# A change to a kernel

A Trainium2 kernel in raw Bass. Each change is traced through the code before it is run; then its result is given, and at the end why.

## The inputs

From the reference program:

~~~python
D_MODEL = 1024
BATCH = 1
SEQ = 512
DEPTH = 2
DEC_BATCH = 1
DEC_SEQ = 32
PAST_LEN = 256
CHUNK = 64
D_MIX = D_MODEL
D_POOL = D_MIX // 4
POOL_WINDOWS = (2, 4, 8, 16)
POOL_GROUP = D_POOL // len(POOL_WINDOWS)
POOL_HIST = max(POOL_WINDOWS) - 1
D_CONF = (D_MIX - D_POOL) // 2
CONF_WIDTH = 31
D_SC = D_MIX - D_POOL - D_CONF
SC_WIDTH = 3
D_IN = D_POOL + 2 * D_CONF + 3 * D_SC
PEER_HEADS = 8
PEER_NKEYS = 128
PEER_EXPERTS = PEER_NKEYS * PEER_NKEYS
PEER_TOPK = 16
PEER_DKEY = 128
PEER_DHALF = PEER_DKEY // 2
PEER_BLOCK = 128
EPS = 1e-6
kernel_name = 'hybrid_pool_conformer_shortconv_peer_step'
_drawn_inputs = setup_inputs
def setup_inputs(seed: int = 0) -> dict:
    key = jax.random.key(seed)
    ks = jax.random.split(key, 24)
    def nrm(k, shape, scale):
        return jax.random.normal(k, shape, jnp.float32) * scale
    return {
        'x_prompt': nrm(ks[0], (BATCH, SEQ, D_MODEL), 1.0),
        'x_sample': nrm(ks[1], (DEC_BATCH, DEC_SEQ, D_MODEL), 1.0),
        'state_pool': nrm(ks[2], (DEPTH, DEC_BATCH, POOL_HIST, D_POOL), 1.0),
        'state_dwconv': nrm(ks[3], (DEPTH, DEC_BATCH, CONF_WIDTH - 1, D_CONF), 0.5),
        'state_shortconv': nrm(ks[4], (DEPTH, DEC_BATCH, SC_WIDTH - 1, D_SC), 1.0),
        'g_mix': 1.0 + nrm(ks[5], (DEPTH, D_MODEL), 0.02),
        'w_in': nrm(ks[6], (DEPTH, D_MODEL, D_IN), D_MODEL ** -0.5),
        'w_pool': nrm(ks[7], (DEPTH, len(POOL_WINDOWS), POOL_GROUP, POOL_GROUP), POOL_GROUP ** -0.5),
        'pool_scale': 1.0 + nrm(ks[8], (DEPTH, D_POOL), 0.02),
        'w_dw': nrm(ks[9], (DEPTH, CONF_WIDTH, D_CONF), CONF_WIDTH ** -0.5),
        'b_dw': nrm(ks[10], (DEPTH, D_CONF), 0.02),
        'ln_g': 1.0 + nrm(ks[11], (DEPTH, D_CONF), 0.02),
        'ln_b': nrm(ks[12], (DEPTH, D_CONF), 0.02),
        'w_sc': nrm(ks[13], (DEPTH, SC_WIDTH, D_SC), SC_WIDTH ** -0.5),
        'w_out': nrm(ks[14], (DEPTH, D_MIX, D_MODEL), D_MIX ** -0.5),
        'g_ffn': 1.0 + nrm(ks[15], (DEPTH, D_MODEL), 0.02),
        'w_q': nrm(ks[16], (DEPTH, D_MODEL, PEER_HEADS * PEER_DKEY), D_MODEL ** -0.5),
        'sub_keys': nrm(ks[17], (DEPTH, PEER_HEADS, 2, PEER_NKEYS, PEER_DHALF), PEER_DHALF ** -0.5),
        'expert_u': nrm(ks[18], (DEPTH, PEER_EXPERTS, D_MODEL), D_MODEL ** -0.5),
        'expert_v': nrm(ks[19], (DEPTH, PEER_EXPERTS, D_MODEL), PEER_HEADS ** -0.5),
        'g_final': 1.0 + nrm(ks[20], (D_MODEL,), 0.02),
    }
def setup_inputs(seed=0):
    import zlib
    import numpy as np
    out = dict(_drawn_inputs(seed))
    spreads = {}
    factors = {'ln_b': 2.804, 'g_final': 2.953}
    for name, (base, spread) in spreads.items():
        noise = np.random.default_rng([zlib.crc32(name.encode()), seed]).standard_normal(out[name].shape)
        drawn = base * np.exp(spread * noise) if base else spread * noise
        out[name] = __import__('jax').numpy.asarray(drawn.astype(out[name].dtype))
    for name, factor in factors.items():
        out[name] = (out[name] * factor).astype(out[name].dtype)
    return out
~~~

## The kernel

This version passes the check below. Parts that the changes do not touch are left out, as marked.

~~~python
import math
from contextlib import ExitStack
import concourse.bass as bass
from concourse import mybir
ALU = mybir.AluOpType
ACT = mybir.ActivationFunctionType
AX = mybir.AxisListType
F32 = mybir.dt.float32
U32 = mybir.dt.uint32
I32 = mybir.dt.int32
P = 128
RING = 13
GROUP = 8
TICKS = 42
EPS = 1e-6
LOWEST = -3.0e38
NORM, NORM_ROWS, TURN_X, HT_SET, PROJ_A, PROJ_B, GATE_SIGMOID, HISTORY, GLU = 0, 1, 2, 3, 4, 6, 6, 6, 7
CONV, PROJ_C, POOLING, SH_COPY, POOL_MIX, POOL_KEEP, SHORT, MEAN, CENTRE = 8, 8, 9, 9, 10, 11, 12, 12, 13
OUT_A, OUT_B, SQUARE, VAR, SCALE, SILU, REPEAT, OUT_C, STATES, X1 = 13, 14, 14, 15, 16, 17, 18, 18, 19, 19
STD2, NORM2, TURN_X1, HT2_SET, QUERY, SCORES, ROUTE, FINISH, LOAD_X = 20, 21, 22, 23, 24, 26, 27, 39, 24
# ... lines 21 to 40 left out
def build(nc, A, O):
    DEPTH, D = A["g_mix"].shape
    SEQ, LS = A["x_prompt"].shape[1], A["x_sample"].shape[1]
    DP, DC, DSC = A["state_pool"].shape[3], A["state_dwconv"].shape[3], A["state_shortconv"].shape[3]
    HP, HC, HS = A["state_pool"].shape[2], A["state_dwconv"].shape[2], A["state_shortconv"].shape[2]
    NE = A["expert_u"].shape[1]
    HEADS, NK, DH = A["sub_keys"].shape[1], A["sub_keys"].shape[3], A["sub_keys"].shape[4]
    TOPK = 16
    KPICK = HEADS * TOPK
    DC8 = D // P
    CP, CC, CS = DP // P, DC // P, DSC // P
    D_IN = DP + 2 * DC + 3 * DSC
    WINDOWS = (2, 4, 8, 16)
    TILES = SEQ // P + 1
    ITEMS = len(ORDER)
    COPIES = P // LS
    SPICK = KPICK // COPIES
# ... lines 58 to 69 left out
        return COPIES if is_sample(m) else 1
    def outputs_state(m):
        return ORDER[m][1] >= TILES - 2
    def state_count(m):
# ... lines 74 to 79 stand in the diff
        if not t0 <= tick < t1:
            return range(0)
        whole = sum(weight[t0:t1])
        return range(*(lo + math.floor((hi - lo) * sum(weight[t0:t]) / whole + 1e-9) for t in (tick, tick + 1)))
# ... lines 84 to 90 left out
        both = [((i + 0.5) / len(part), p, key) for p, part in enumerate((some, others)) for i, key in enumerate(part)]
        return [key for _, _, key in sorted(both)]
    FETCHES = [key for n in range(ITEMS + 1) for tick in range(TICKS) for key in merged(u_at(n, tick), v_at(n, tick))]
    AT = {key: i for i, key in enumerate(FETCHES)}
    assert len(AT) == sum(picks(v) + width(v) for v in range(ITEMS))
    def landed(engine, key):
        engine.wait_ge(s_row[AT[key] % RING], 16 * (AT[key] // RING + 1))
    def done(engine, key):
        engine.wait_ge(s_free[AT[key] % RING], AT[key] // RING + 1)
# ... lines 100 to 105 left out
    GROUPS = [(v, g) for v in range(ITEMS) for g in range(width(v) // GROUP)]
    def groups_at(n, tick):
        after = v_at(n, tick + 1) if tick + 1 < TICKS else v_at(n + 1, 0)
# ... lines 109 to 125 left out
    with ExitStack() as ctx:
# ... lines 127 to 130 left out
        def sem(name):
            return ctx.enter_context(nc.semaphore(name))
        w_in = sb("w_in_sb", [P, DC8, D_IN])
        w_out = sb("w_out_sb", [P, DC8, D])
        w_q = sb("w_q_sb", [P, DC8, D])
        keys = sb("keys", [P, HEADS, NK])
        rows = sb("rows", [P, RING, D])
        xb = sb("x_mix", [P, D])
        x_out = sb("x_out", [P, D])
        hT = sb("hT", [P, DC8, P])
# ... lines 141 to 143 left out
        zbuf = sb("zbuf", [P, CC, HC + P])
        ubuf = sb("ubuf", [P, CP, HP + P])
# ... lines 146 to 155 left out
        ident = sb("ident", [P, P])
# ... lines 157 to 160 left out
        chan = sb("chan", [P, DEPTH, CC, HC + 1 + 3 + HS + 1])
        gain = sb("gain", [P, DEPTH, 2 * DC8 + CP])
# ... lines 163 to 167 left out
        keys_1 = nc.dram_tensor("keys_1", [P, HEADS * NK], F32).ap()
        NCH = HC + 1 + 3 + HS + 1
        TAP, BIAS, LNG, LNB, STAP = 0, HC + 1, HC + 2, HC + 3, HC + 4
        upper = work[:, 0:1024]
        zc = work[:, 0:384].rearrange("p (c t) -> p c t", c=CC)
        sig = work[:, 384:768].rearrange("p (c t) -> p c t", c=CC)
        lnstd = work[:, 384:512]
        win_a = work[:, 384:384 + CP * (HP + P)].rearrange("p (c t) -> p c t", c=CP)
        win_b = work[:, 672:672 + CP * (HP + P)].rearrange("p (c t) -> p c t", c=CP)
# ... lines 177 to 182 stand in the diff
        tv = work[:, 1024:1088].rearrange("p (h q k) -> p h q k", h=2, q=2)
        ti = work[:, 1088:1152].bitcast(U32).rearrange("p (h q k) -> p h q k", h=2, q=2)
        tif = work[:, 1152:1216].rearrange("p (h q k) -> p h q k", h=2, q=2)
# ... lines 186 to 190 left out
        psA, psB, psH, acc = ps("psA"), ps("psB"), ps("psH"), ps("acc")
        def tri(ap):
            return ap.rearrange("p (c t) -> p c t", t=P)
        p_u, p_val, p_gate = tri(psB[:, 0:256]), tri(psB[:, 256:640]), tri(psB[:, 640:1024])
        p_sh, p_sb = tri(psA[:, 0:384]), tri(psA[:, 384:768])
# ... lines 196 to 201 stand in the diff
        STATE_CHUNKS = [(ubuf, c, HP) for c in range(CP)] + [(zbuf, c, HC) for c in range(CC)] + \
# ... lines 203 to 209 stand in the diff
        s_wpz = sem("w_pool_cleared")
        s_wp = sem("w_pool_loaded")
        s_kld = sem("keys_loaded")
        s_ktT = sem("keys_turned")
        s_kset = sem("keys_set")
        s_k1 = sem("second_keys_copied")
        s_k1st = sem("second_keys_stored")
        s_k1ld = sem("second_keys_loaded")
        s_win = [sem(f"w_in_loaded_{j}") for j in range(4)]
        s_wout = sem("w_out_loaded")
        s_wq = sem("w_q_loaded")
        s_pA = sem("first_projection_made")
# ... lines 222 to 224 left out
        s_qry = sem("queries_made")
        s_sc2 = sem("last_scores_made")
# ... lines 227 to 234 left out
        s_hT = sem("hT_set")
        s_sig = sem("gate_sigmoid")
        s_z = sem("glu_set")
# ... lines 238 to 247 left out
        s_yp = sem("yT_pool_set")
        s_yb = sem("yT_conf_set")
        s_yc = sem("yT_short_set")
# ... lines 251 to 260 left out
        s_hT2 = sem("ffn_hT_set")
        s_h = sem("h_turned_back")
        s_qT = sem("queries_copied")
        s_sc = sem("first_scores_made")
# ... lines 265 to 288 left out
        def x_source(m):
# ... lines 290 to 293 left out
            return A["x_prompt"][0, m * P:(m + 1) * P, :]
        def x_loads(m):
            return 16 * sum(loads(i) for i in range(m + 1))
        def final_column(v):
            return 4 + 2 * (5, 6, 7, 8, 9).index(v)
        @block.sync
# ... lines 300 to 314 stand in the diff
                                 A["w_in"][l, 2 * j * P:(2 * j + 2) * P, :].rearrange("(c p) n -> p c n", p=P))\
                        .then_inc(s_win[j], 16)
            def load_w_out(l):
                sp.dma_start(w_out[:, :, :], A["w_out"][l].rearrange("(c p) n -> p c n", p=P)).then_inc(s_wout, 16)
            def load_w_q(l):
                sp.dma_start(w_q[:, :, :], A["w_q"][l].rearrange("(c p) n -> p c n", p=P)).then_inc(s_wq, 16)
            def load_keys():
                for l in range(DEPTH):
                    sp.dma_start(rows[:, 2 + l, :].rearrange("p (h q d) -> p h q d", h=HEADS, q=2),
                                 A["sub_keys"][l].rearrange("h q n d -> n h q d")).then_inc(s_kld, 16)
            def load_w_pool(l):
                sp.wait_ge(s_wpz, 1)
                for g in range(len(WINDOWS)):
                    r = 64 * (g % 2)
                    sp.dma_start(w_pool[r:r + 64, g // 2, r:r + 64], A["w_pool"][l, g]).then_inc(s_wp, 16)
# ... lines 330 to 338 left out
            def load_states(m):
                l = layer(m)
                sp.wait_ge(s_idsT, m)
                sp.dma_start(upper[0:HP, 0:DP], A["state_pool"][l, 0]).then_inc(s_hst, 16)
                sp.dma_start(upper[0:HC, DP:DP + DC], A["state_dwconv"][l, 0]).then_inc(s_hst, 16)
                sp.dma_start(upper[0:HS, DP + DC:D], A["state_shortconv"][l, 0]).then_inc(s_hst, 16)
            def store_states(m):
                l, o = layer(m), "sample" if is_sample(m) else "prompt"
                sp.wait_ge(s_nsc, state_count(m))
                sp.dma_start(O["new_pool_" + o][l, 0], upper[0:HP, 0:DP]).then_inc(s_nso, 16)
                sp.dma_start(O["new_dwconv_" + o][l, 0], upper[0:HC, DP:DP + DC]).then_inc(s_nso, 16)
                sp.dma_start(O["new_shortconv_" + o][l, 0], upper[0:HS, DP + DC:D]).then_inc(s_nso, 16)
# ... lines 351 to 359 stand in the diff
                    sp.wait_ge(s_x1, m + 1)
# ... lines 361 to 366 stand in the diff
                        sp.wait_ge(s_xost, 16 * i)
                    else:
                        sp.wait_ge(s_k1st, 16)
                    sp.wait_ge(s_xst, 16 * (v + 1))
                    sp.dma_start(x_out[0:width(v), :], x_mid[rows_of(v), :]).then_inc(s_xo, 16)
                for i, v in sums_at(n, tick):
                    if X_PLAN[i][0] == "sum":
                        sp.wait_ge(s_yend, v + 1)
                        sp.dma_start(x_mid[rows_of(v), :], x_out[0:width(v), :]).then_inc(s_xost, 16)
                for i, v in norms_at(n, tick):
# ... lines 377 to 379 left out
                    sp.dma_start(dst, x_out[0:width(v), :]).then_inc(s_xost, 16)
                if n == SWITCH:
                    before = sum(layer(m) == 0 for m in range(ITEMS))
                    if tick == SWITCH_W_IN:
                        sp.wait_ge(s_pC, before)
                        load_w_in(1)
                        sp.wait_ge(s_ya, before)
                        load_w_pool(1)
                    if tick == SWITCH_W_OUT:
# ... lines 389 to 395 stand in the diff
                        sp.dma_start(keys[:, :, :].rearrange("p h n -> p (h n)"), keys_1).then_inc(s_k1ld, 16)
                if (n, tick) == (ITEMS - 1, 1):
                    sp.wait_ge(s_xst, 16 * ITEMS)
                    sp.wait_ge(s_xn2, ITEMS)
                    sp.dma_start(xb[:, :], A["g_final"].rearrange("(a d) -> a d", a=1).partition_broadcast(P))\
# ... lines 401 to 407 stand in the diff
            load_w_q(0)
            for tick in range(TICKS):
                mixer(0, tick)
            for n in range(ITEMS + 2):
                for tick in range(TICKS):
# ... lines 413 to 419 left out
        def _(pool):
            nc.gpsimd.memset(w_pool[:, :, :], 0.0).then_inc(s_wpz, 1)
            nc.gpsimd.memset(ident[:, :], 0.0).then_inc(s_const, 1)
# ... lines 423 to 426 left out
            for at, (kind, m, i) in enumerate(FETCHES):
                j = at % RING
                if kind == "u":
                    if is_sample(m) and i == 0:
                        pool.wait_ge(s_ids, 4 * m + 4)
                    elif i % SPICK == 0:
                        pool.wait_ge(s_ids, 4 * m + i // SPICK + 1)
                    table, index = eu, ids[:, i:i + 1]
                else:
                    if i == 0:
# ... lines 437 to 442 stand in the diff
                                             in_offset=bass.IndirectOffsetOnAxis(ap=index, axis=0))\
                    .then_inc(s_row[j], 16)
        @block.scalar
        def _(act):
            steps = [0]
            def step(ins):
                ins.then_inc(act_step, 1)
                steps[0] += 1
            def settle():
                act.wait_ge(act_step, steps[0])
            def rms_std(src, junk, out, n, done):
                step(nc.scalar.activation(junk, src, ACT.Square, accum_out=stat[0:n, out:out + 1]))
                settle()
                nc.scalar.activation(stat[0:n, out + 1:out + 2], stat[0:n, out:out + 1], ACT.Sqrt,
                                     bias=eps[0:n, :], scale=1.0 / D).then_inc(done, 1)
            def norm_rows(m, col, inverted, done):
# ... lines 459 to 461 left out
                nc.scalar.activation(xn, xb[:, :], ACT.Copy, scale=stat[:, col + 1:col + 2]).then_inc(done, 1)
            def keep_keys():
                act.wait_ge(s_ktT, 1)
                nc.scalar.copy(keys[:, :, :].rearrange("p h n -> p (h n)"), acc[:, :]).then_inc(s_kset, 1)
                nc.scalar.copy(x_out[:, :], psH[:, :]).then_inc(s_k1, 1)
            def mixer(m, tick):
                l = layer(m)
# ... lines 469 to 477 stand in the diff
                    norm_rows(m, 0, s_inv1, s_xn)
                if tick == GATE_SIGMOID:
                    act.wait_ge(s_pA, m + 1)
                    nc.scalar.activation(sig[:, :, 0:L], p_gate[:, :, 0:L], ACT.Sigmoid).then_inc(s_sig, 1)
                if tick == SH_COPY:
                    act.wait_ge(s_pC, m + 1)
                    nc.scalar.copy(shc[:, :, 0:L], p_sh[:, :, 0:L]).then_inc(s_sh, 1)
                if tick == POOL_KEEP:
                    act.wait_ge(s_ya, m + 1)
                    for c in range(CP):
                        step(nc.scalar.activation(yT[:, c, 0:L], p_ya[:, c, 0:L], ACT.Copy,
                                                  scale=gain[:, l, 2 * DC8 + c:2 * DC8 + c + 1]))
# ... lines 490 to 497 stand in the diff
                    act.wait_ge(s_var, m + 1)
                    nc.scalar.activation(lnstd[:, 0:L], p_var[:, 0:L], ACT.Sqrt, bias=eps[:, :],
                                         scale=1.0 / DC).then_inc(s_lstd, 1)
                if tick == SILU:
                    act.wait_ge(s_xhat, m + 1)
                    for c in range(CC):
                        step(nc.scalar.activation(yT[:, CP + c, 0:L], zc[:, c, 0:L], ACT.Silu,
                                                  bias=chan[:, l, c, LNB:LNB + 1], scale=chan[:, l, c, LNG:LNG + 1]))
                    settle()
                    act.sem_inc(s_yb, 1)
                if tick == STD2:
                    act.wait_ge(s_x1, m + 1)
                    rms_std(xb[:, :], psA[:, :], 2, P, s_std2)
# ... lines 511 to 517 stand in the diff
                        nc.scalar.copy(qT[:, 4 * q:4 * q + 4, :], tri(psB[:, 512 * q:512 * q + 512]))\
                            .then_inc(s_qT, 1)
                if tick == FINISH:
                    act.wait_ge(s_e, m + 1)
# ... lines 522 to 526 left out
            def keep_coefficients(n):
                act.wait_ge(s_cturn, n + 1)
                nc.scalar.copy(coefT[:, n % 2, 0:width(n)], psH[:, 0:width(n)]).then_inc(s_cT, 1)
            def lay_out(v, g):
                k = GROUPS.index((v, g))
                act.wait_ge(s_cT, v + 1)
                if k >= 2:
                    u, before = GROUPS[k - 2]
                    done(act, ("v", u, GROUP * (before + 1) - 1))
                dst, src = laid[:, k % 2 * GROUP:(k % 2 + 1) * GROUP], coefT[:, v % 2, :]
                if is_sample(v):
                    src = src[:, g * GROUP:(g + 1) * GROUP]
                else:
                    dst = dst.rearrange("p (b a) -> p b a", a=4)
                    src = src.rearrange("p (a b) -> p b a", a=4)[:, g * GROUP // 4:(g + 1) * GROUP // 4, :]
                nc.scalar.copy(dst, src).then_inc(s_strip, 1)
            def final_std(i, v):
                n = width(v)
                if X_PLAN[i][0] == "both":
                    act.wait_ge(s_yend, v + 1)
# ... lines 547 to 555 stand in the diff
                        gelu_of(v)
                    for v in ended(n, tick, TURN):
                        keep_coefficients(v)
                    for i, v in norms_at(n, tick):
                        final_std(i, v)
                    if n + 1 < ITEMS:
                        mixer(n + 1, tick)
                    for v, g in groups_at(n, tick):
                        lay_out(v, g)
        @block.tensor
        def _(pe):
            def turn(out, in_, n=P):
# ... lines 568 to 585 stand in the diff
                last.then_inc(s_ktT, 1)
            def project_out(m, c, start, stop):
                pe.wait_ge(s_wout, 16 * (layer(m) + 1))
                for half in (0, 512):
                    last = nc.tensor.matmul(psA[:, half:half + 512], yT[:, c, :], w_out[:, c, half:half + 512],
                                            start=start, stop=stop)
                if stop:
                    last.then_inc(s_mix, 1)
            def project(m, dst, first, k):
                pe.wait_ge(s_win[k // 2], 16 * (layer(m) + 1))
                for c in range(DC8):
                    o = first + c * P
                    last = nc.tensor.matmul(dst[:, c * P:c * P + width(m)], w_in[:, k, o:o + P], hT[:, k, 0:width(m)],
                                            start=k == 0 and c % 4 == 0, stop=k == DC8 - 1, skip_group_check=True)
                return last
            def mixer(m, tick):
                l = layer(m)
                L = width(m)
                if tick == NORM:
                    if is_sample(m):
                        pe.wait_ge(s_hst, 48 * samples(m))
                        for i, (_, _, n) in enumerate(STATE_CHUNKS):
                            last = turn(psB[:, i * 32:i * 32 + n], upper[0:n, i * P:(i + 1) * P], n)
                        last.then_inc(s_hstT, 1)
                if tick == TURN_X:
                    pe.wait_ge(s_xn, m + 1)
                    for c in range(DC8):
                        last = turn(psA[:, c * P:(c + 1) * P], xn[:, c * P:(c + 1) * P])
# ... lines 614 to 618 left out
                for first, dst, o, made in ((PROJ_A, psB, 0, s_pA), (PROJ_B, psA, D, s_pB)):
                    if tick in (first, first + 1):
                        for k in range(4 * (tick - first), 4 * (tick - first) + 4):
                            last = project(m, dst, o, k)
                            if k < DC8 - 1:
                                yield
                        if tick == first + 1:
                            last.then_inc(made, 1)
                if tick == PROJ_C:
                    pe.wait_ge(s_z, m + 1)
                    for k in range(DC8):
                        last = nc.tensor.matmul(p_sc2[:, 0, 0:L], w_in[:, k, 2 * D:D_IN], hT[:, k, 0:L],
                                                start=k == 0, stop=k == DC8 - 1)
                    last.then_inc(s_pC, 1)
                if tick == POOL_MIX:
                    pe.wait_ge(s_wp, 16 * (l + 1) * len(WINDOWS))
                    pe.wait_ge(s_pd, m + 1)
                    for c in range(CP):
                        last = nc.tensor.matmul(p_ya[:, c, 0:L], w_pool[:, c, :], pdif[:, c, 0:L],
# ... lines 638 to 645 stand in the diff
                        last = nc.tensor.matmul(p_mean[:, 0:L], ones[:, :], zc[:, c, 0:L],
                                                start=c == 0, stop=c == CC - 1)
                    last.then_inc(s_mean, 1)
                if tick == OUT_A:
                    pe.wait_ge(s_yc, m + 1)
                    project_out(m, 0, True, False)
# ... lines 652 to 657 left out
                if tick == VAR:
                    pe.wait_ge(s_sq, m + 1)
                    for c in range(CC):
                        last = nc.tensor.matmul(p_var[:, 0:L], ones[:, :], sig[:, c, 0:L],
                                                start=c == 0, stop=c == CC - 1)
                    last.then_inc(s_var, 1)
# ... lines 664 to 680 left out
                if tick == TURN_X1:
# ... lines 682 to 684 left out
                    for c in range(DC8):
                        last = turn(psB[:, c * P:(c + 1) * P], xn[:, c * P:(c + 1) * P])
                    last.then_inc(s_t2, 1)
                if tick in (QUERY, QUERY + 1):
                    if tick == QUERY:
                        pe.wait_ge(s_hT2, m + 1)
                        pe.wait_ge(s_wq, 16 * (l + 1))
                    for k in range(4 * (tick - QUERY), 4 * (tick - QUERY) + 4):
                        for h in range(HEADS):
                            last = nc.tensor.matmul(psB[:, h * P:(h + 1) * P], w_q[:, k, h * P:(h + 1) * P], hT[:, k, :],
                                                    start=k == 0 and h % 4 == 0, stop=k == DC8 - 1,
                                                    skip_group_check=True)
                        if k < DC8 - 1:
                            yield
                    if tick == QUERY + 1:
                        last.then_inc(s_qry, 1)
                if tick == SCORES:
                    if l == 0:
                        pe.wait_ge(s_kset, 1)
                    else:
# ... lines 705 to 711 stand in the diff
                                o = 512 * half + NK * (h % 4)
                                last = nc.tensor.matmul(dst[:, o:o + NK], qT[r, h, :], keys[r, h, :],
                                                        start=True, stop=True)
                        last.then_inc(made, 1)
                if tick == FINISH:
                    pe.wait_ge(s_idf, m + 1)
                    turn(psA[:, 0:L], idf[0:L, :], L).then_inc(s_iT, 1)
            def turn_h(n):
                if n:
                    pe.wait_ge(s_cT, n)
                pe.wait_ge(s_hT2, n + 1)
                for c in range(DC8):
                    last = turn(psH[:, c * P:(c + 1) * P], hT[:, c, :])
                last.then_inc(s_h, 1)
            def turn_coefficients(n):
                pe.wait_ge(s_coef, n + 1)
                if is_sample(n):
                    for q in range(COPIES):
                        r = slice(q * LS, (q + 1) * LS)
                        last = nc.tensor.matmul(psH[r, 0:LS], coef[r, 0:SPICK], ident[r, r], start=True, stop=True)
                else:
                    last = turn(psH[:, 0:P], coef[:, :])
                last.then_inc(s_cturn, 1)
            def add_tokens(some):
                for half in (0, 512):
                    for _, v, i in some:
                        at = AT["v", v, i]
# ... lines 739 to 746 left out
                        first = (k % 2 * GROUP + i % GROUP + 1) * LS - 1 - b
                        last = nc.tensor.matmul(acc[LS * a:LS * (a + 1), half:half + 512], strip[:, first:first + LS],
                                                rows[:, at % RING, half:half + 512], start=b == 0, stop=b == LS - 1,
# ... lines 750 to 762 stand in the diff
                        turn_coefficients(v)
                    if tick == TURN_H and n + 1 < ITEMS:
                        turn_h(n + 1)
                    tokens = v_at(n, tick)
                    some = 2 if u_at(n, tick) else 4
# ... lines 768 to 775 left out
        def _(dve):
            steps = [0]
            def step(ins):
                ins.then_inc(dve_step, 1)
                steps[0] += 1
            def settle(back=0):
                if steps[0] > back:
                    dve.wait_ge(dve_step, steps[0] - back)
# ... lines 784 to 786 left out
            def consts():
# ... lines 788 to 791 left out
                dve.sem_inc(s_ones, 1)
                dve.wait_ge(s_const, 3)
                chain(nc.vector.tensor_copy(iota_f[:, :], iota_i[:, :]))
                for g, w in enumerate(WINDOWS):
                    r = slice(64 * (g % 2), 64 * (g % 2) + 64)
                    step(nc.vector.tensor_scalar(rcnt[r, g // 2, :], iota_f[r, 0:TOPK], 1.0, float(w),
# ... lines 798 to 812 stand in the diff
                return nc.vector.tensor_tensor(
                    hT[:, :, :], ps_src[:, :].rearrange("p (c t) -> p c t", t=P),
# ... lines 815 to 827 stand in the diff
                        else:
                            step(nc.vector.scalar_tensor_tensor(out=zc[:, c, 0:L], in0=z, scalar=w,
                                                                in1=zc[:, c, 0:L], op0=ALU.mult, op1=ALU.add))
            def histories(m):
                for buf, h in ((zbuf, HC), (ubuf, HP), (mbuf, HS)):
                    if first_tile(m):
                        chain(nc.vector.memset(buf[:, :, 0:h], 0.0))
                    elif not is_sample(m):
                        chain(nc.vector.tensor_copy(buf[:, :, 0:h], buf[:, :, P:P + h]))
                yield
            def pool_windows(m):
                L = width(m)
# ... lines 840 to 891 left out
            def top16(some):
                back = len(some) - 1
                n = 512 // len(some)
                rest = [left[:, i * n:i * n + values.shape[-1]] for i, (values, _, _) in enumerate(some)]
                for values, out_v, _ in some:
                    step(nc.vector.max(out_v[:, 0:8], values))
                for values, out_v, out_i in some:
                    settle(back)
                    step(nc.vector.max_index(out_i[:, 0:8], out_v[:, 0:8], values))
                yield
                for (values, out_v, _), r in zip(some, rest):
                    step(nc.vector.match_replace(r, out_v[:, 0:8], values, LOWEST))
                yield
                for (_, out_v, _), r in zip(some, rest):
                    settle(back)
                    step(nc.vector.max(out_v[:, 8:16], r))
                for (_, out_v, out_i), r in zip(some, rest):
                    settle(back)
                    step(nc.vector.max_index(out_i[:, 8:16], out_v[:, 8:16], r))
                settle()
# ... lines 912 to 923 stand in the diff
                    step(nc.vector.tensor_tensor(
                        cand[:, h, :, :], tv[:, h, 0, :].unsqueeze(2).to_broadcast([P, TOPK, TOPK]),
                        tv[:, h, 1, :].unsqueeze(1).to_broadcast([P, TOPK, TOPK]), ALU.add))
                settle()
                yield from top16([(cand[:, h, :, :].rearrange("p a b -> p (a b)"),
# ... lines 929 to 988 left out
            def mixer(m, tick):
                l, L = layer(m), width(m)
# ... lines 991 to 993 left out
                if tick == HT_SET:
                    if is_sample(m):
# ... lines 996 to 998 left out
                        step(nc.vector.tensor_copy(zbuf[:, :, 0:HC], ph[:, CP:CP + CC, 0:HC]))
                        step(nc.vector.tensor_copy(mbuf[:, :, 0:HS], ph[:, CP + CC:DC8, 0:HS]))
                        settle()
                        dve.sem_inc(s_hist, 1)
                        yield
# ... lines 1004 to 1012 stand in the diff
                    dve.sem_inc(s_z, 1)
                if tick == POOLING:
                    yield from pool_windows(m)
                    yield
# ... lines 1017 to 1022 stand in the diff
                    yield from short_conv(m)
                if tick == CENTRE:
                    dve.wait_ge(s_mean, m + 1)
                    nc.vector.scalar_tensor_tensor(
                        out=zc[:, :, 0:L], in0=p_mean[:, 0:L].unsqueeze(1).to_broadcast([P, CC, L]),
                        scalar=-1.0 / DC, in1=zc[:, :, 0:L], op0=ALU.mult, op1=ALU.add).then_inc(s_d, 1)
# ... lines 1029 to 1034 left out
                if tick == REPEAT and is_sample(m):
# ... lines 1036 to 1038 left out
                    dve.sem_inc(s_yr, 1)
# ... lines 1040 to 1069 left out
            def take_row(n, r):
# ... lines 1071 to 1074 left out
                nc.vector.tensor_tensor_reduce(rows[:, j, :], rows[:, j, :], psH[:, :], 1.0, 0.0,
                                               ALU.mult, ALU.add, dots[:, r:r + 1]).then_inc(s_free[j], 1)
            def take_sums(i, v):
# ... lines 1078 to 1080 left out
                nc.vector.tensor_tensor(x_out[0:n, :], acc[0:n, :], x_out[0:n, :], ALU.add).then_inc(s_yend, 1)
            def final_norm(v):
                n, col = width(v), final_column(v)
                dve.wait_ge(s_gfin, 16)
                dve.wait_ge(s_fstd, NORMS.index(v) + 1)
                chain(invert_std(col, n))
# ... lines 1087 to 1093 stand in the diff
                for tick in range(TICKS):
                    for i, v in sums_at(n, tick):
                        take_sums(i, v)
# ... lines 1097 to 1112 left out
def kernel(**inputs):
# ... lines 1114 to 1119 left out
    for name in _INS:
        a = _np.ascontiguousarray(inputs[name])
        arrays[f"in_{name}"] = a
        ins[name] = nc.dram_tensor(f"in_{name}", a.shape, _mybir.dt.from_np(a.dtype), kind="ExternalInput").ap()
# ... lines 1124 to 1126 left out
    for _ in range(2):
# ... lines 1128 to 1134 left out
~~~

## The check

Each version is built for the chip and then run in the instruction-level simulator with its race detector on. The run must end, and the outputs must be finite and agree with the reference within bounds. A version can fail by a data race, a semaphore race, a deadlock, NaN or inf, wrong values, a read of memory that it has not written, or a refusal by the build. The simulator fills memory that was never written with NaN and refuses most reads of bytes that still belong to an earlier tile. The race detector takes semaphore waits and drains, with what follows from them, as order. Queue order serves between TensorE's matmuls and transposes, except in the row-tile case below; on another engine it does not order a compute instruction's write after an earlier compute instruction's read, whatever the distance. It also counts as data races, when nothing orders them, two engines on one PSUM bank and 32-partition quadrant, reads included; two matmuls from different row tiles of one tiling mode into one bank and quadrant; and two Pool instructions in which different Q7 cores both read or both write the same 16 partitions, the cores being counted from each operand's start partition. A wait on an engine's compute instruction covers its earlier compute instructions. Most reads of SBUF or PSUM bytes last written under another tensor's name are refused, padding included.

## Change 1, to the kernel above

~~~diff
--- before.py
+++ after.py
@@ -74,6 +74,10 @@
         return sum(outputs_state(i) for i in range(m + 1))
     def samples(m):
         return sum(is_sample(i) for i in range(m + 1))
+    def queried(m):
+        return m + HEADS // 2
+    def copied(m, q):
+        return 2 * m + 3 + q
     def above(m):
         return ORDER.index((layer(m) - 1, ORDER[m][1]))
     def share(weight, t0, t1, lo, hi, tick):
@@ -177,6 +181,8 @@
         pdif = work[:, 960:1216].rearrange("p (c t) -> p c t", c=CP)
         shc = yT[:, CP + CC:DC8, :]
         qT = work[:, 0:1024].rearrange("p (h t) -> p h t", t=P)
+        prod = rows[:, 5:9, :].rearrange("p r d -> p (r d)")[:, 0:(HC + 1) * P].rearrange("p (k t) -> p k t", t=P)
+        qT0 = rows[:, RING - 1, :].rearrange("p (h t) -> p h t", t=P)
         cand = work[:, 0:512].rearrange("p (h a b) -> p h a b", h=2, a=TOPK)
         left = work[:, 512:1024]
         onehot = [work[:, o:o + 512].rearrange("p (h s m) -> p h s m", h=2, s=TOPK) for o in (0, 512)]
@@ -196,6 +202,11 @@
         p_sc01, p_sc2 = tri(psA[:, 768:1024]), tri(psB[:, 0:128])
         p_mean, p_var = psB[:, 768:896], psB[:, 896:1024]
         p_ya = tri(psB[:, 512:768])
+        q0 = [tri(ps[:, o:o + 256]) for ps in (psB, psH) for o in (0, 512)]
+        def scores0(pair, h, half):
+            o = 512 * (pair % 2) + 256 * half + NK * h
+            return (psA, psB)[pair // 2][:, o:o + NK]
+        p_u0, p_c2 = tri(acc[:, 0:256]), acc[:, 512:640]
         TAPS = HC // CONV_TICKS + 1
         def taps_of(tick):
             return range(TAPS * (tick - CONV), min(TAPS * (tick - CONV + 1), HC + 1))
@@ -203,7 +214,13 @@
                        [(mbuf, c, HS) for c in range(CS)]
         s_const = sem("consts_made")
         s_ones = sem("vector_consts_made")
-        s_prm = sem("params_loaded")
+        s_prm = sem("taps_loaded")
+        s_gn = sem("gains_loaded")
+        s_gnT = sem("gains_turned")
+        s_gnS = sem("gains_stored")
+        s_u0 = sem("first_u_made")
+        s_p2 = sem("first_tap_products_made")
+        s_c2 = sem("first_tap_sums_made")
         s_prmT = sem("params_turned")
         s_prmS = sem("params_stored")
         s_gfin = sem("g_final_loaded")
@@ -300,15 +317,16 @@
         def _(sp):
             def load_params():
                 for l in range(DEPTH):
+                    for name, r, n in (("g_mix", 0, DC8), ("g_ffn", DC8, DC8), ("pool_scale", 2 * DC8, CP)):
+                        sp.dma_start(rows[r:r + n, 1, l * P:(l + 1) * P],
+                                     A[name][l].rearrange("(c p) -> c p", p=P)).then_inc(s_gn, 16)
+                for l in range(DEPTH):
                     taps = rows[0:NCH, 0, l * DC:(l + 1) * DC]
                     sp.dma_start(taps[TAP:TAP + HC + 1, :], A["w_dw"][l]).then_inc(s_prm, 16)
                     sp.dma_start(taps[BIAS:BIAS + 1, :], A["b_dw"][l:l + 1, :]).then_inc(s_prm, 16)
                     sp.dma_start(taps[LNG:LNG + 1, :], A["ln_g"][l:l + 1, :]).then_inc(s_prm, 16)
                     sp.dma_start(taps[LNB:LNB + 1, :], A["ln_b"][l:l + 1, :]).then_inc(s_prm, 16)
                     sp.dma_start(taps[STAP:NCH, :], A["w_sc"][l]).then_inc(s_prm, 16)
-                    for name, r, n in (("g_mix", 0, DC8), ("g_ffn", DC8, DC8), ("pool_scale", 2 * DC8, CP)):
-                        sp.dma_start(rows[r:r + n, 1, l * P:(l + 1) * P],
-                                     A[name][l].rearrange("(c p) -> c p", p=P)).then_inc(s_prm, 16)
             def load_w_in(l):
                 for j in range(4):
                     sp.dma_start(w_in[:, 2 * j:2 * j + 2, :],
@@ -351,9 +369,6 @@
             def mixer(m, tick):
                 if tick == 0 and is_sample(m):
                     load_states(m)
-                if m == 0 and tick == SQUARE:
-                    sp.wait_ge(s_k1, 1)
-                    sp.dma_start(keys_1, x_out[:, :]).then_inc(s_k1st, 16)
                 if tick == STD2 and outputs_state(m):
                     store_states(m)
                 if tick == X1:
@@ -361,6 +376,9 @@
                     sp.dma_start(x_mid[rows_of(m), :], xb[0:width(m), :]).then_inc(s_xst, 16)
                 if tick == LOAD_X and m + 1 < ITEMS:
                     load_x(m + 1)
+                if tick == LOAD_X and m == 0:
+                    sp.wait_ge(s_k1, 1)
+                    sp.dma_start(keys_1, x_out[:, :]).then_inc(s_k1st, 16)
             def edges(n, tick):
                 for i, v in loads_at(n, tick):
                     if i:
@@ -389,7 +407,7 @@
                         sp.wait_ge(s_mix, before)
                         load_w_out(1)
                     if tick == SWITCH_W_Q:
-                        sp.wait_ge(s_qry, before)
+                        sp.wait_ge(s_qry, queried(before - 1))
                         load_w_q(1)
                         sp.wait_ge(s_sc2, before)
                         sp.wait_ge(s_k1st, 16)
@@ -401,7 +419,6 @@
                         .then_inc(s_gfin, 16)
             load_x(0)
             load_params()
-            load_w_in(0)
             load_keys()
             load_w_pool(0)
             load_w_out(0)
@@ -437,6 +454,8 @@
                         pool.wait_ge(s_idsT, m + 1)
                     a, b = place(m, i)
                     table, index = ev, idsT[:, m % 2, LS * a + b:LS * a + b + 1]
+                if at == RING - 1:
+                    pool.wait_ge(s_sc2, 1)
                 if at >= RING:
                     pool.wait_ge(s_free[j], at // RING)
                 nc.gpsimd.indirect_dma_start(out=rows[:, j, :], out_offset=None, in_=table[:, :],
@@ -469,9 +488,7 @@
                 L = width(m)
                 if tick == NORM:
                     act.wait_ge(s_x, x_loads(m))
-                    if m == 0:
-                        act.wait_ge(s_prmS, 2)
-                    else:
+                    if m:
                         act.wait_ge(s_idsT, m)
                     rms_std(xb[:, :], psA[:, :], 0, P, s_std1)
                 if tick == NORM_ROWS:
@@ -490,8 +507,6 @@
                     settle()
                     act.sem_inc(s_yp, 1)
                 if tick == SQUARE:
-                    if m == 0:
-                        keep_keys()
                     act.wait_ge(s_d, m + 1)
                     nc.scalar.activation(sig[:, :, 0:L], zc[:, :, 0:L], ACT.Square).then_inc(s_sq, 1)
                 if tick == VAR:
@@ -511,7 +526,7 @@
                 if tick == NORM2:
                     norm_rows(m, 2, s_inv2, s_xn2)
                 if tick == SCORES:
-                    act.wait_ge(s_qry, m + 1)
+                    act.wait_ge(s_qry, queried(m))
                     if outputs_state(m):
                         act.wait_ge(s_nso, 48 * state_count(m))
                     for q in range(2):
@@ -547,9 +562,31 @@
                 else:
                     act.wait_ge(s_xo, 16 * (i + 1))
                 rms_std(x_out[0:n, :], work[0:n, 0:D], final_column(v), n, s_fstd)
+            def first_products():
+                act.wait_ge(s_z, 1)
+                for k in range(HC + 1):
+                    step(nc.scalar.activation(prod[:, k, :], zbuf[:, CC - 1, k:k + P], ACT.Copy,
+                                              scale=chan[:, 0, CC - 1, k:k + 1]))
+                settle()
+                act.sem_inc(s_p2, 1)
+            def first_queries():
+                for pair in range(HEADS // 2):
+                    act.wait_ge(s_qry, pair + 1)
+                    nc.scalar.copy(qT0[:, 2 * pair:2 * pair + 2, :], q0[pair])\
+                        .then_inc(s_qT, 1)
+            for j in range(4):
+                act.dma_start(w_in[:, 2 * j:2 * j + 2, :],
+                              A["w_in"][0, 2 * j * P:(2 * j + 2) * P, :].rearrange("(c p) n -> p c n", p=P))\
+                    .then_inc(s_win[j], 16)
             act.wait_ge(s_ones, 1)
-            for tick in range(TICKS):
+            for tick in range(SCORES):
                 mixer(0, tick)
+                if tick == GATE_SIGMOID:
+                    first_products()
+                if tick == NORM2:
+                    keep_keys()
+            first_queries()
+            mixer(0, FINISH)
             for n in range(ITEMS + 2):
                 for tick in range(TICKS):
                     for v in ended(n, tick, GELU):
@@ -568,18 +605,21 @@
                 return nc.tensor.transpose(out, in_, ident[0:n, 0:n])
             def params():
                 pe.wait_ge(s_const, 3)
-                pe.wait_ge(s_prm, 16 * 8 * DEPTH)
+                pe.wait_ge(s_gn, 16 * 3 * DEPTH)
+                for l in range(DEPTH):
+                    n = 2 * DC8 + CP
+                    last = turn(psH[:, l * 64:l * 64 + n], rows[0:n, 1, l * P:(l + 1) * P], n)
+                last.then_inc(s_gnT, 1)
+                pe.wait_ge(s_prm, 16 * 5 * DEPTH)
                 for l in range(DEPTH):
                     for c in range(CC):
                         o = (l * CC + c) * 64
-                        turn(acc[:, o:o + NCH], rows[0:NCH, 0, l * DC + c * P:l * DC + (c + 1) * P], NCH)
-                for l in range(DEPTH):
-                    n = 2 * DC8 + CP
-                    last = turn(psH[:, l * 64:l * 64 + n], rows[0:n, 1, l * P:(l + 1) * P], n)
+                        last = turn(acc[:, o:o + NCH], rows[0:NCH, 0, l * DC + c * P:l * DC + (c + 1) * P], NCH)
                 last.then_inc(s_prmT, 1)
             def turn_keys():
                 pe.wait_ge(s_kld, 16 * DEPTH)
-                pe.wait_ge(s_prmS, 2)
+                pe.wait_ge(s_gnS, 1)
+                pe.wait_ge(s_prmS, 1)
                 for l, dst in enumerate((acc, psH)):
                     for h in range(HEADS):
                         last = turn(dst[:, h * P:(h + 1) * P], rows[:, 2 + l, h * P:(h + 1) * P])
@@ -638,8 +678,6 @@
                                                 start=True, stop=True)
                     last.then_inc(s_ya, 1)
                 if tick == MEAN:
-                    if m == 0:
-                        turn_keys()
                     pe.wait_ge(s_yp, m + 1)
                     pe.wait_ge(s_zc, m + 1)
                     for c in range(CC):
@@ -705,7 +743,7 @@
                         pe.wait_ge(s_k1ld, 16)
                     for q, dst, made in ((0, psA, s_sc), (1, psB, s_sc2)):
                         yield
-                        pe.wait_ge(s_qT, 2 * m + 1 + q)
+                        pe.wait_ge(s_qT, copied(m, q))
                         for h in range(4 * q, 4 * q + 4):
                             for half in range(2):
                                 r = slice(half * DH, (half + 1) * DH)
@@ -750,13 +788,82 @@
                                                 skip_group_check=True)
                         if half:
                             last.then_inc(s_free[at % RING], 1)
+            def first_projection():
+                pe.wait_ge(s_hT, 1)
+                for k in range(DC8):
+                    pe.wait_ge(s_win[k // 2], 16)
+                    for c in range(CP, DC8):
+                        last = nc.tensor.matmul(psB[:, c * P:(c + 1) * P], w_in[:, k, c * P:(c + 1) * P], hT[:, k, :],
+                                                start=k == 0 and c in (CP, 4), stop=k == DC8 - 1,
+                                                skip_group_check=True)
+                last.then_inc(s_pA, 1)
+                pe.wait_ge(s_prmS, 1)
+                for k in range(DC8):
+                    for c in range(CP):
+                        last = nc.tensor.matmul(p_u0[:, c, :], w_in[:, k, c * P:(c + 1) * P], hT[:, k, :],
+                                                start=k == 0 and c == 0, stop=k == DC8 - 1, skip_group_check=True)
+                last.then_inc(s_u0, 1)
+            def first_conv():
+                pe.wait_ge(s_p2, 1)
+                for k in range(HC + 1):
+                    last = nc.tensor.matmul(p_c2, ident[:, :], prod[:, k, :], start=k == 0, stop=k == HC)
+                last.then_inc(s_c2, 1)
+            def first_queries():
+                pe.wait_ge(s_hT2, 1)
+                pe.wait_ge(s_wq, 16)
+                def queries(pair):
+                    for k in range(DC8):
+                        for h in (2 * pair, 2 * pair + 1):
+                            last = nc.tensor.matmul(q0[pair][:, h % 2, :], w_q[:, k, h * P:(h + 1) * P], hT[:, k, :],
+                                                    start=k == 0 and h % 2 == 0, stop=k == DC8 - 1,
+                                                    skip_group_check=True)
+                    last.then_inc(s_qry, 1)
+                def scores(pair):
+                    for h in (2 * pair, 2 * pair + 1):
+                        for half in range(2):
+                            r = slice(half * DH, (half + 1) * DH)
+                            last = nc.tensor.matmul(scores0(pair, h % 2, half), qT0[r, h, :], keys[r, h, :], start=True, stop=True)
+                    return last
+                queries(0)
+                pe.wait_ge(s_kset, 1)
+                pe.wait_ge(s_qT, 1)
+                scores(0).then_inc(s_sc, 1)
+                queries(1)
+                pe.wait_ge(s_qT, 2)
+                scores(1).then_inc(s_sc, 1)
+                pe.wait_ge(s_k1, 1)
+                queries(2)
+                queries(3)
+                pe.wait_ge(s_qT, 4)
+                turn_h(0)
+                scores(2)
+                scores(3).then_inc(s_sc2, 1)
             params()
             pe.wait_ge(s_ones, 1)
-            for tick in range(TICKS):
-                if tick == ROUTE:
-                    turn_h(0)
+            for _ in mixer(0, TURN_X):
+                pass
+            first_projection()
+            for tick in (PROJ_B, PROJ_B + 1, PROJ_C):
                 for _ in mixer(0, tick):
                     pass
+            for _ in mixer(0, POOL_MIX):
+                pass
+            first_conv()
+            pe.wait_ge(s_yc, 1)
+            pe.wait_ge(s_yp, 1)
+            project_out(0, 0, True, False)
+            for _ in mixer(0, MEAN):
+                pass
+            project_out(0, 1, False, False)
+            for tick in (VAR, OUT_B, OUT_C):
+                for _ in mixer(0, tick):
+                    pass
+            turn_keys()
+            for _ in mixer(0, TURN_X1):
+                pass
+            first_queries()
+            for _ in mixer(0, FINISH):
+                pass
             for n in range(ITEMS + 1):
                 for tick in range(TICKS):
                     for v in ended(n, tick, TURN):
@@ -798,15 +905,19 @@
                                                  ALU.add, ALU.min))
                 settle()
                 chain(nc.vector.reciprocal(rcnt[:, :, :], rcnt[:, :, :]))
+            def gains():
+                dve.wait_ge(s_gnT, 1)
+                nc.vector.tensor_copy(
+                    gain[:, :, :],
+                    psH[:, 0:DEPTH * 64].rearrange("p (g r) -> p g r", r=64)[:, :, 0:2 * DC8 + CP])\
+                    .then_inc(s_gnS, 1)
+                dve.wait_ge(s_gnS, 1)
+            def channels():
                 dve.wait_ge(s_prmT, 1)
                 nc.vector.tensor_copy(
                     chan[:, :, :, :].rearrange("p l c r -> p (l c) r"),
                     acc[:, 0:DEPTH * CC * 64].rearrange("p (g r) -> p g r", r=64)[:, :, 0:NCH]).then_inc(s_prmS, 1)
-                nc.vector.tensor_copy(
-                    gain[:, :, :],
-                    psH[:, 0:DEPTH * 64].rearrange("p (g r) -> p g r", r=64)[:, :, 0:2 * DC8 + CP])\
-                    .then_inc(s_prmS, 1)
-                dve.wait_ge(s_prmS, 2)
+                dve.wait_ge(s_prmS, 1)
             def invert_std(col, n=P):
                 return nc.vector.reciprocal(stat[0:n, col + 1:col + 2], stat[0:n, col + 1:col + 2])
             def scale_turned(ps_src, l, first):
@@ -815,13 +926,14 @@
                     gain[:, l, first:first + DC8].unsqueeze(2).to_broadcast([P, DC8, P]), ALU.mult)
             def taps(m, some):
                 l, L = layer(m), width(m)
+                chunks = CC if m else CC - 1
                 for k in some:
                     if k % 3 == 2:
                         yield
-                    for c in range(CC):
+                    for c in range(chunks):
                         z = zbuf[:, c, k:k + L]
                         w = chan[:, l, c, k:k + 1]
-                        settle(CC - 1 if k else 0)
+                        settle(chunks - 1 if k else 0)
                         if k == 0:
                             step(nc.vector.tensor_scalar(zc[:, c, 0:L], z, w, chan[:, l, c, BIAS:BIAS + 1],
                                                          ALU.mult, ALU.add))
@@ -912,12 +1024,16 @@
             def top_keys(m, pair):
                 q = pair // 2
                 src = psB if q else psA
-                if pair == 0:
-                    dve.wait_ge(s_sc, m + 1)
+                some = [(h, half) for h in range(2) for half in range(2)]
+                if m == 0 and pair < 2:
+                    dve.wait_ge(s_sc, pair + 1)
+                elif m == 0:
+                    dve.wait_ge(s_sc2, 1)
+                elif pair == 0:
+                    dve.wait_ge(s_sc, m + 2)
                     dve.wait_ge(s_sc2, m + 1)
-                yield from top16([(src[:, o:o + NK], tv[:, h, half, :], ti[:, h, half, :])
-                                  for h in range(2) for half in range(2)
-                                  for o in (512 * half + NK * (2 * (pair % 2) + h),)])
+                yield from top16([(src[:, o:o + NK] if m else scores0(pair, h, half), tv[:, h, half, :], ti[:, h, half, :])
+                                  for h, half in some for o in (512 * half + NK * (2 * (pair % 2) + h),)])
                 chain(nc.vector.tensor_copy(tif[:, :, :, :], ti[:, :, :, :]))
             def top_sums(m, pair):
                 for h in range(2):
@@ -1004,9 +1120,14 @@
                     dve.wait_ge(s_t1, m + 1)
                     scale_turned(psA, l, 0).then_inc(s_hT, 1)
                 if tick == HISTORY:
-                    yield from histories(m)
-                    dve.wait_ge(s_pA, m + 1)
-                    step(nc.vector.tensor_copy(ubuf[:, :, HP:HP + L], p_u[:, :, 0:L]))
+                    if m:
+                        yield from histories(m)
+                        dve.wait_ge(s_pA, m + 1)
+                    else:
+                        dve.wait_ge(s_u0, 1)
+                    step(nc.vector.tensor_copy(ubuf[:, :, HP:HP + L], (p_u if m else p_u0)[:, :, 0:L]))
+                    if m == 0:
+                        settle()
                 if tick == GLU:
                     dve.wait_ge(s_sig, m + 1)
                     chain(nc.vector.tensor_tensor(zbuf[:, :, HC:HC + L], p_val[:, :, 0:L], sig[:, :, 0:L], ALU.mult))
@@ -1017,6 +1138,10 @@
                 if CONV <= tick < CONV + CONV_TICKS:
                     yield from taps(m, taps_of(tick))
                     if tick == CONV + CONV_TICKS - 1:
+                        if m == 0:
+                            dve.wait_ge(s_c2, 1)
+                            step(nc.vector.tensor_scalar(zc[:, CC - 1, :], p_c2, chan[:, l, CC - 1, BIAS:BIAS + 1], None,
+                                                         ALU.add))
                         settle()
                         dve.sem_inc(s_zc, 1)
                 if tick == SHORT:
@@ -1087,7 +1212,17 @@
                 nc.vector.scalar_tensor_tensor(out=x_out[0:n, :], in0=x_out[0:n, :], scalar=stat[0:n, col + 1:col + 2],
                                                in1=xb[0:n, :], op0=ALU.mult, op1=ALU.mult).then_inc(s_fin, 1)
             consts()
-            for tick in range(TICKS):
+            gains()
+            for tick in (NORM_ROWS, HT_SET):
+                for _ in mixer(0, tick):
+                    pass
+            channels()
+            for _ in histories(0):
+                pass
+            for tick in (GLU, CONV, HISTORY, CONV + 1, CONV + 2, SHORT, CONV + 3):
+                for _ in mixer(0, tick):
+                    pass
+            for tick in range(CENTRE, TICKS):
                 for _ in mixer(0, tick):
                     pass
             for n in range(ITEMS + 2):
~~~

### Trace

1. Hunks in order.
 - Helpers `queried` and `copied` give new counts for `s_qry` and `s_qT`.
 - Views `prod` (rows slots 5 to 8) and `qT0` (rows slot 12) are added.
 - PSUM views `q0`, `scores0`, `p_u0` and `p_c2` are added over psA, psB, psH and acc.
 - Semaphores `s_gn`, `s_gnT`, `s_gnS`, `s_u0`, `s_p2`, `s_c2` are added.
 - Sync: parameter loads are split. The `keys_1` store moves from SQUARE to LOAD_X. The `s_qry` wait changes, and `load_w_in(0)` leaves this queue.
 - Pool: fetch 12 gains a wait on `s_sc2`.
 - Scalar: the `s_prmS` wait goes. `keep_keys` moves to NORM2. `first_products`, `first_queries` and the four w_in loads are new.
 - Tensor: `params` is split, `turn_keys` moves, and item 0 gets `first_projection`, `first_conv` and `first_queries`.
 - Vector: `gains` and `channels` are split. Item 0's taps cover two chunks. `top_keys` has new waits and sources, and item 0's ticks are reordered.

2. Counts. Item 0 increments `s_qry` four times, once per pair, and later items once. `queried(0)` is 4 and `queried(1)` is 5, both right. The Scalar engine's SCORES tick is not run for item 0, since its loop is `range(SCORES)`. `s_qT` gets four from item 0, so item 1 needs 5 and 6; `copied(1, 0)` is 2 + 3 + 0 = 5 and `copied(1, 1)` is 6. `s_sc` gets two from item 0, so item 1 needs 3, and `m + 2` is 3. `s_sc2` gets one per item, and `m + 1` holds.

3. Parameters. The gains are turned into psH, and `s_gnT` orders the copy into `gain`. The taps are turned into acc[0:384], and `s_prmT` orders the copy into `chan`. Could the Scalar engine read either too early, now that its `s_prmS` wait is gone? POOL_KEEP reads `gain` after `s_ya`, which follows the pooled differences made after `gains()`. `first_products` reads `chan` after `s_z`, which comes after `channels()` on the Vector engine. Both reads are ordered.

4. `first_projection`. Chunks 2 to 7 go to psB[256:1024], with start at c = 2 (bank 0) and c = 4 (bank 1), one start per bank. The u chunks go to acc[0:256] after `pe.wait_ge(s_prmS, 1)`, so the turned taps have already been read. In `HISTORY` the Vector engine waits for `s_u0`. Order on that engine is GLU (7), CONV (8), HISTORY (6), then CONV + 1 = 9, which is also POOLING. `ubuf` is therefore written and settled before the windows read it.

5. `first_products` and `first_conv`. `prod` needs 31 * 128 = 3968 elements and slots 5 to 8 hold 4096. The last product reads zbuf columns 30 to 157 of 158. The histories are cleared through `chain` before `s_z`. The 31 identity matmuls accumulate in acc[512:640], bank 1 of acc, while `p_u0` is in bank 0. No bank is shared. `s_c2` precedes the bias addition and `s_zc` follows it.

6. Deadlock around these. The Scalar engine waits for `s_z` after it has given `s_sig`, and GLU needs only that. Tensor waits `s_pd`, then `s_p2`, then `s_yc` and `s_yp`. The Vector engine's SHORT comes before CONV + 3, the tick that waits `s_c2`, and `first_conv` was issued earlier. The length of CONV_TICKS is in left-out lines; the new sequence agrees with 4. No cycle appears.

7. `turn_keys` writes acc and psH. The tensor queue has passed MEAN's `pe.wait_ge(s_zc, m + 1)`, which covers the Vector reads of `p_u0` and `p_c2`, and `turn_keys` waits for `s_gnS`. `keep_keys` at NORM2 waits for `s_ktT`, which does not depend on NORM2. It closes.

8. The row slots. Fetches can now start once pair 0 is routed, before the last scores. `prod` has been consumed before `s_c2`, hence before routing. Slot 12 holds `qT0`, and `if at == RING - 1: pool.wait_ge(s_sc2, 1)` holds fetch 12 until `scores(3)` completes. The keys in slots 2 and 3 were turned before `s_sc`. It closes.

9. The banks between engines in `first_queries`. Queries of pairs 0 to 3 use psB bank 0, psB bank 1, psH bank 0 and psH bank 1. Scores of pairs 0 to 3 use psA bank 0, psA bank 1, psB bank 0 and psB bank 1. `scores(2)` comes after `pe.wait_ge(s_qT, 4)`, so the copies out of psB are over. While the Vector engine reads pair 0 in psA bank 0, `scores(1)` writes bank 1. Writing psH waits for `s_k1`, and `turn_h(0)` comes after `s_qT` 4. No two engines meet.

10. The same code within the tensor engine. `r = slice(half * DH, (half + 1) * DH)` with DH = 64 gives operands on partitions 0:64 for half 0 and 64:128 for half 1. These are two row tiles of 64 rows. Which banks do they write? `scores0` computes `o = 512 * (pair % 2) + 256 * half + NK * h`. For pair 0:
 - h 0, half 0: psA[0:128], rows 0 to 63.
 - h 0, half 1: psA[256:384], rows 64 to 127.
 - h 1, half 0: psA[128:256], rows 0 to 63.
 - h 1, half 1: psA[384:512], rows 64 to 127.
 A bank holds 512 fp32, so all four are in psA bank 0, and each writes all 128 output partitions, thus all four quadrants. Pair 1 does the same in psA bank 1 (512 to 1023), pair 2 in psB bank 0 and pair 3 in psB bank 1.

11. Does anything separate them? The loop issues the four matmuls with no wait between, and only the last carries an increment. Later items use `o = 512 * half + NK * (h % 4)`, which puts half 0 in bank 0 and half 1 in bank 1, so each row tile keeps its own bank. The new layout groups by pair instead and loses that. The Trainium skill's PSUM page says two TensorE writes from different row tiles of one tiling mode into one bank and quadrant raise a collision. In the check, queue order does not serve across row tiles of one tiling mode that write one bank and quadrant. Disjoint columns do not help, because the rule goes by bank and quadrant.

12. The other new matmuls use full 128-row operands: `first_projection`, `first_conv` and `queries`. `project_out(0, 0)` waits for `s_yc` and `s_yp` before taking psA. The remaining OUT lines are left out and not judged.

13. Weighing. Counts, slot reuse and cross-engine order close. The fault is in `scores(0)`: its first two matmuls, on rows 0:64 and 64:128, both write psA bank 0 with nothing between them. This holds on every schedule, and no earlier fault was found. The forecast is a data race by a PSUM bank conflict between row tiles, reported at item 0's first scores.

Verdict before the run: it fails with a data race (chance of passing: 4 in 100).

### Result

The version failed with a data race.

~~~text
PsumBankConflict: PSUM bank conflict (core 0): PE WRITE(psA) and the earlier PE WRITE(psA) both use PSUM bank 0, partitions 0-31, and nothing orders them: the earlier instruction is PE instruction #248 and engine PE is only synchronized with PE instructions through #247. PSUM collision: two Tensor Engine matmuls from different row tiles (stationary operands at SBUF partitions 0 and 64, tiling mode 64x128) write the same PSUM bank quadrant (partitions 0-127 and 0-127) without ordering. The PE array runs different row tiles of one tiling mode concurrently; on trn2 this is NRT error 1004 (PSUM_COLLISION) at 4 or more fp32 columns per matmul and silently wrong sums at 1-2 columns.
Prior Instruction I-10191 :  PE Matmult wait:S[queries_copied]>=1 out=[dt.float32@psA_set:[[1024, 128], [1, 128]]] in=[dt.float32@keys_set:[[1024, 64], [1, 128]], dt.float32@rows_set+12288:[[13312, 64], [1, 128]]] start_tensor_calc=True stop_tensor_calc=True tile_size=(64, 128) tile_position=(0, 0) 
Current Instruction I-10192 :  PE Matmult out=[dt.float32@psA_set+256:[[1024, 128], [1, 128]]] in=[dt.float32@keys_set+65536:[[1024, 64], [1, 128]], dt.float32@rows_set+864256:[[13312, 64], [1, 128]]] start_tensor_calc=True stop_tensor_calc=True tile_size=(64, 128) tile_position=(64, 0) 
~~~

## Trying a fix

Steps 10 and 11 found it: PE instruction #248 is pair 0's half 1 at psA+256, tile position (64, 0), colliding with half 0 at (0, 0) in bank 0. Banks must follow `half`, without pair 1 entering banks the Vector engine reads for pair 0; `acc` is free.

~~~diff
--- before.py
+++ after.py
@@ -205,6 +205,6 @@
         q0 = [tri(ps[:, o:o + 256]) for ps in (psB, psH) for o in (0, 512)]
         def scores0(pair, h, half):
-            o = 512 * (pair % 2) + 256 * half + NK * h
-            return (psA, psB)[pair // 2][:, o:o + NK]
+            o = 512 * half + NK * (2 * (pair % 2) + h)
+            return (psA, acc, psB, psB)[pair][:, o:o + NK]
         p_u0, p_c2 = tri(acc[:, 0:256]), acc[:, 512:640]
         TAPS = HC // CONV_TICKS + 1
~~~

Every pair now puts half 0 in bank 0 and half 1 in bank 1. Pair 1 writes `acc` after `s_kset`, so the Scalar copy is over, while pair 0 is read from psA. Pairs 2 and 3 share psB, but both finish before `s_sc2`. Counts and `top_keys` follow unchanged. The risk is a left-out early writer of `acc`, or a fault in the reordered item 0 that this error hid; passing is likely. Chance of passing: 80 in 100.

The patched version passed the check.

The run confirms the bank layout: no later collision or race appeared, though the patched version was not run on a chip. The patch cures the fault and gives up no overlap of the change; the scores only change their PSUM columns, and pair 1's move to `acc`. One reading of the message, given before the patch, is wrong: in "the earlier instruction is PE instruction #248" the number belongs to I-10191, half 0 at column 0. The write at psA+256 is I-10192.

## Why change 1 failed

The Trainium skill's PSUM page gives the rule: different row tiles may not write one bank and quadrant at the same time, and software has to keep them apart. Before the change, `512 * half` in the scores' column offset gave each row tile its own bank, so queue order was enough. A chip would be harmed too: each matmul writes 128 columns, where error 1004 is reported from 4 up.

The trace in hindsight. The forecast was right, and by the real cause. Step 10 decided it by computing the four column ranges of psA bank 0, and step 11 by finding no wait between the matmuls and contrasting `o = 512 * half + NK * (h % 4)` of later items. The recounts hold: `queried(1)` = 5, `copied(1, 0)` = 5, `copied(1, 1)` = 6, 31 * 128 = 3968. Step 6 leaned on CONV_TICKS being 4, step 8 on left-out routing and fetch lines, and step 12 left the OUT lines unjudged. The patched version keeps the count changes and the reuse of slots 5 to 8 and 12, and the check raised no objection there. Step 9's bank list describes the failing layout; in the patched version pair 1's scores are in `acc`, and pairs 2 and 3 share both banks of psB.

To carry over. When matmuls that contract over only part of the 128 partitions are given new PSUM columns, compute the bank and quadrants of each row tile's output: two row tiles of one tiling mode that would write the same quadrant of one bank need different banks or quadrants, or a wait or an explicit drain between them, even at disjoint columns.
